# A change to a kernel

A Trainium2 kernel in Tile for eight cores. Each change is traced through the code before it is run; then its result is given, and at the end why.

## The inputs

From the reference program:

~~~python
D_MODEL = 4096
BATCH = 1
SEQ = 256
DEPTH = 1
HEAD_DIM = 128
N_HEADS = D_MODEL // HEAD_DIM
N_HEADS_A = N_HEADS // 2
N_HEADS_B = N_HEADS - N_HEADS_A
D_A = N_HEADS_A * HEAD_DIM
D_B = N_HEADS_B * HEAD_DIM
D_MIX = D_A + D_B
DILATED_PATTERNS = ((128, 1), (512, 4), (2048, 16))
Q_BLOCK = 128
NSA_KV_HEADS = 2
NSA_GROUP = N_HEADS_B // NSA_KV_HEADS
D_KV_B = NSA_KV_HEADS * HEAD_DIM
CMP_BLOCK = 32
CMP_STRIDE = 16
CMP_HIDDEN = 2 * HEAD_DIM
SLC_BLOCK = 64
SLC_TOP = 16
SLC_LOCAL = 2
WIN_B = 512
NORM_EPS = 1e-6
kernel_name = 'hybrid_dilated_nsa_block'
_drawn_inputs = setup_float32
def setup_float32(seed: int = 0) -> dict:
    key = jax.random.key(0)
    ks = jax.random.split(key, 14)
    d_in = sum(_in_widths())
    f = CMP_BLOCK * HEAD_DIM
    nrm = jax.random.normal
    return {
        'x': nrm(ks[0], (BATCH, SEQ, D_MODEL), jnp.float32),
        'norm_g': 1.0 + 0.02 * nrm(ks[1], (DEPTH, D_MODEL), jnp.float32),
        'w_in': nrm(ks[2], (DEPTH, D_MODEL, d_in), jnp.float32) * D_MODEL ** -0.5,
        'cmp_k_pe': 0.1 * nrm(ks[3], (DEPTH, CMP_BLOCK, HEAD_DIM), jnp.float32),
        'cmp_k_w1': nrm(ks[4], (DEPTH, f, CMP_HIDDEN), jnp.float32) * f ** -0.5,
        'cmp_k_w2': nrm(ks[5], (DEPTH, CMP_HIDDEN, HEAD_DIM), jnp.float32) * CMP_HIDDEN ** -0.5,
        'cmp_v_pe': 0.1 * nrm(ks[6], (DEPTH, CMP_BLOCK, HEAD_DIM), jnp.float32),
        'cmp_v_w1': nrm(ks[7], (DEPTH, f, CMP_HIDDEN), jnp.float32) * f ** -0.5,
        'cmp_v_w2': nrm(ks[8], (DEPTH, CMP_HIDDEN, HEAD_DIM), jnp.float32) * CMP_HIDDEN ** -0.5,
        'out_g_a': 1.0 + 0.02 * nrm(ks[9], (DEPTH, D_A), jnp.float32),
        'out_g_b': 1.0 + 0.02 * nrm(ks[10], (DEPTH, D_B), jnp.float32),
        'w_out': nrm(ks[11], (DEPTH, D_MIX, D_MODEL), jnp.float32) * D_MIX ** -0.5,
        'final_g': 1.0 + 0.02 * nrm(ks[12], (D_MODEL,), jnp.float32),
    }
def setup_float32(seed=0):
    import zlib
    import numpy as np
    out = dict(_drawn_inputs(seed))
    spreads = {}
    factors = {'norm_g': 3.205,
     'cmp_k_pe': 8.0,
     'out_g_a': 30.867,
     'out_g_b': 32.096,
     'final_g': 8.297,
     'cmp_v_pe': 5.465}
    for name, (base, spread) in spreads.items():
        noise = np.random.default_rng([zlib.crc32(name.encode()), seed]).standard_normal(out[name].shape)
        drawn = base * np.exp(spread * noise) if base else spread * noise
        out[name] = jnp.asarray(drawn.astype(out[name].dtype))
    for name, factor in factors.items():
        out[name] = (out[name] * factor).astype(out[name].dtype)
    return out
def setup_inputs():
    return {k: jnp.asarray(v).astype(jnp.bfloat16) for k, v in setup_float32(0).items()}
~~~

## The kernel

This version passes the check below.

~~~python
import math
import numpy as np
import concourse.bass as bass
from concourse import mybir
from concourse.libnrt import PhysicalAddress, get_dma_mask_from_physical, logical_to_physical_core_id
F32 = mybir.dt.float32
BF16 = mybir.dt.bfloat16
ALU = mybir.AluOpType
ACT = mybir.ActivationFunctionType
AX = mybir.AxisListType
ET = mybir.EngineType
NEG = -1.0e30
EPS = 1e-6
QA, KA, VA, ZA, QB, KV, ZB, GB = 0, 2048, 4096, 6144, 8192, 10240, 11776, 13824
CORES = ("core_a", "core_b", "hbm")
def input_shard_spec():
    return {
        "x": (None, None, CORES),
        "norm_g": (None, CORES),
        "cmp_k_pe": (None, CORES, None),
        "cmp_k_w1": (None, CORES, None),
        "cmp_v_pe": (None, CORES, None),
        "cmp_v_w1": (None, CORES, None),
        "out_g_a": (None, CORES),
        "out_g_b": (None, CORES),
        "w_out": (None, None, CORES),
        "final_g": (CORES,),
    }
def _slopes():
    sl = (2.0 ** (-8.0 * np.arange(1, 17) / 16)).astype(np.float32).reshape(8, 1, 2)
    return np.ascontiguousarray(np.broadcast_to(sl, (8, 128, 2)))
def kernel(tc, ins, outs):
    nc = tc.nc
    x, w_in, w_out, out = ins["x"], ins["w_in"], ins["w_out"], outs[0]
    sl_np = _slopes()
    sl_d = nc.inline_tensor(sl_np, name="slope_const")
    pe_, dve, act, pool, sp = nc.tensor, nc.vector, nc.scalar, nc.gpsimd, nc.sync
    groups = [list(range(8))]
    with (
        tc.sbuf_pool(name="sb", bufs=1) as sb,
        tc.sbuf_pool(name="wp", bufs=33) as wp,
        tc.sbuf_pool(name="tmp", bufs=3) as tp,
        tc.psum_pool(name="ps", bufs=8) as pp,
        tc.manual_schedule(),
    ):
        def bank(dt=F32):
            t = pp.tile([128, 512 if dt == F32 else 1024], dt, name="bank", tag="bank")
            return t
        xn = sb.tile([128, 2, 512], BF16, name="xn")
        ng = sb.tile([128, 4], BF16, name="ng")
        x_s = [sb.tile([128, 130 if p == 3 else 128], F32, name=f"x_s{p}") for p in range(4)]
        x_all = [sb.tile([128, 8, 130 if p == 3 else 128], F32, name=f"x_all{p}") for p in range(4)]
        idf = sb.tile([128, 128], F32, name="idf")
        idb = sb.tile([128, 128], BF16, name="idb")
        onesb = sb.tile([128, 128], BF16, name="onesb")
        rows = sb.tile([128, 128], BF16, name="rows")
        hg = sb.tile([128, 4, 128], BF16, name="hg")
        pc = sb.tile([128, 4, 128], BF16, name="pc")
        cols = sb.tile([128, 12], F32, name="cols")
        mA = sb.tile([128, 384], F32, name="mA")
        mC = sb.tile([128, 2, 15], F32, name="mC")
        cend = sb.tile([128, 2, 15], F32, name="cend")
        rvis = sb.tile([128, 2], F32, name="rvis")
        slp = sb.tile([128, 2], F32, name="slp")
        jrow = sb.tile([128, 384], F32, name="jrow")
        mB = sb.tile([128, 384], F32, name="mB")
        biasA = sb.tile([128, 2, 384], F32, name="biasA")
        biasB = sb.tile([128, 2, 384], F32, name="biasB")
        biasC = sb.tile([128, 2, 30], F32, name="biasC")
        warm = sb.tile([128, 512], BF16, name="warm")
        rr = sb.tile([128, 2], F32, name="rr")
        mhalf = sb.tile([128, 2], F32, name="mhalf")
        R = sb.tile([128, 256], F32, name="R")
        gates = sb.tile([128, 2, 6], F32, name="gates")
        w1 = sb.tile([128, 2, 4, 256], BF16, name="w1")
        w2 = sb.tile([128, 2, 2, 128], BF16, name="w2")
        gfin = sb.tile([128, 512], BF16, name="gfin")
        kv_s = sb.tile([128, 2, 192], BF16, name="kv_s")
        kv_all = sb.tile([128, 2, 1536], BF16, name="kv_all")
        kvg = sb.tile([128, 2, 4, 128], BF16, name="kvg")
        kwT = sb.tile([128, 2, 256], BF16, name="kwT")
        cT = sb.tile([128, 2, 2, 272], BF16, name="cT")
        rl = sb.tile([128, 2, 4, 30], BF16, name="rl")
        h_s = sb.tile([128, 120], F32, name="h_s")
        h_all = sb.tile([128, 8, 120], F32, name="h_all")
        kcmpT = sb.tile([128, 15], BF16, name="kcmpT")
        vcmp = sb.tile([128, 128], BF16, name="vcmp")
        qbT = sb.tile([128, 2, 256], BF16, name="qbT")
        qaT = sb.tile([128, 2, 256], BF16, name="qaT")
        kaT = sb.tile([128, 2, 256], BF16, name="kaT")
        va = sb.tile([128, 2, 256], BF16, name="va")
        I32 = mybir.dt.int32
        cntA, dist, dmod = biasA[:, 1, :], biasA[:, 0, :].bitcast(I32), biasB[:].bitcast(I32)
        oT = sb.tile([128, 2, 256], F32, name="oT")
        hitA = oT[:].rearrange("p a c -> p (a c)")[:, 0:384]
        y_s = [sb.tile([128, 130], F32, name=f"y_s{i}") for i in range(4)]
        y_all = [sb.tile([128, 8, 130], F32, name=f"y_all{i}") for i in range(4)]
        rab = sb.tile([128, 2, 2], F32, name="rab")
        tmpo = sb.tile([128, 2, 512], F32, name="tmpo")
        u_all = [sb.tile([128, 8, 259], F32, name=f"u_all{i}") for i in range(2)]
        shared = [t[:] for t in x_all] + [kv_all[:], h_all[:]] + [t[:] for t in y_all] + [t[:] for t in u_all]
        with tc.collective(replica_groups=groups, shared_outs=shared, sems=15) as cc:
            dve.memset(warm[:], 0.0)
            dve.memset(rows[:], 0.0)
            pool.memset(idf[:], 1.0)
            pool.affine_select(out=idf[:], in_=idf[:], pattern=[[-1, 128]], compare_op=ALU.is_equal,
                               fill=0.0, base=0, channel_multiplier=1)
            pool.tensor_copy(idb[:], idf[:])
            def after(inst, first, reason):
                tc.add_manual_dep(
                    inst.ins, first.ins.name,
                    mybir.DependencyInfo(mybir.DependencyClass.Sync, mybir.DependencyReason.DATA),
                    reason=reason)
            last = []
            DEPTH = 4
            def dma(out_ap, in_ap, paced=True):
                d = sp.dma_start(out=out_ap, in_=in_ap)
                if paced:
                    if len(last) >= DEPTH:
                        after(d, last[-DEPTH], "pace")
                    last.append(d)
                return d
            def kslice(t, i):
                return t.rearrange("(r q p) c -> q p r c", q=4, p=128)[i // 2, :, 4 * (i % 2):4 * (i % 2) + 4, :]
            def wtile():
                return wp.tile([128, 4, 262], BF16, name="wc", tag="wc")
            def wload(c0, i):
                t = wtile()
                dma(t[:, :, 0:256], kslice(w_in[0, :, bass.ds(c0, 256)], i))
                return t
            apid = act.partition_id()
            sp.dma_start(out=xn[:, :, 0:128], in_=x[0, :, 0:128].rearrange("(t p) c -> p t c", p=128))
            sp.dma_start(out=ng[:], in_=ins["norm_g"][0, :].rearrange("(k p) -> p k", p=128))
            sp.dma_start(out=xn[:, :, 128:512], in_=x[0, :, 128:512].rearrange("(t p) c -> p t c", p=128))
            pid = sp.partition_id()
            vpid = dve.partition_id()
            first = {ET.SP: sp.snap((8 - pid) >> 3)}
            vhalf = nc.s_assert_within(vpid >> 2, 0, 1, skip_runtime_bounds_check_because="core index is below 8")
            p256 = sp.snap(pid * 256)
            p192 = sp.snap(pid * 192 + (KV - 64))
            wA = [[wtile()], [], [], []]
            last.append(act.dma_start(out=wA[0][0][:, :, 0:256],
                                      in_=kslice(w_in[0, :, bass.ds(act.snap(apid * 256 + VA), 256)], 0)))
            qb0 = wtile()
            act.dma_start(out=qb0[:, 0:2, 0:256],
                          in_=kslice(w_in[0, :, bass.ds(act.snap(apid * 256 + QB), 256)], 0)[:, 0:2, :])
            act.dma_start(out=rows[0:2, :], in_=ins["out_g_a"][0, :].rearrange("(k p) -> k p", p=128))
            act.dma_start(out=rows[2:4, :], in_=ins["out_g_b"][0, :].rearrange("(k p) -> k p", p=128))
            act.dma_start(out=rows[4:8, :], in_=ins["cmp_k_pe"][0, :, :])
            act.dma_start(out=rows[8:12, :], in_=ins["cmp_v_pe"][0, :, :])
            wbank = bank()
            def warmup(n):
                for _ in range(n):
                    pe_.matmul(wbank[:], warm[:, 0:128], warm[:], start=True, stop=True)
            warmup(4)
            def xpiece(p):
                tx = bank(BF16)
                for tt in range(2):
                    pe_.transpose(tx[:, tt * 128:(tt + 1) * 128], xn[:, tt, p * 128:(p + 1) * 128], idb[:])
                return dve.tensor_tensor(out=x_s[p][:, 0:128].bitcast(BF16), in0=tx[:, 0:256],
                                         in1=ng[:, p:p + 1].to_broadcast([128, 256]), op=ALU.mult)
            ev0 = xpiece(0)
            warmup(1)
            for p in range(1, 4):
                xpiece(p)
            warmup(3)
            for tt in range(2):
                junk = tp.tile([128, 512], BF16, name="junk", tag="junk")
                act.activation(out=junk[:], in_=xn[:, tt, :], func=ACT.Square,
                               accum_out=x_s[3][:, 128 + tt:129 + tt])
            def bcast(i, dst, src, pat, dep=None):
                inc = cc.remote_dma_broadcast_einops(dst, src, remote_sem=cc.sems[i], repeat=pat)
                if dep is not None:
                    after(cc.last_trigger, dep, "order on the DMA engines")
                cc.wait_inc(cc.sems[i], inc, acquire=[dst])
            for i in range(8):
                for a, c0 in enumerate((p256 + VA, p256 + QB, p256 + KA, p256 + QA)):
                    if i or a > 0:
                        if i == 0 and a == 1:
                            dma(qb0[:, 2:4, 0:256], kslice(w_in[0, :, bass.ds(c0, 256)], 0)[:, 2:4, :])
                            after(last[-1], ev0, "after the first piece")
                            wA[a].append(qb0)
                        else:
                            wA[a].append(wload(c0, i))
                        if i == 4 and a == 1:
                            dma(slp[:], sl_d[bass.ds(pid, 1), :, :].rearrange("o p c -> p (o c)"), False)
            def consts_0():
                pool.memset(onesb[:], 1.0)
                pool.memset(mhalf[:], -0.5)
                pool.memset(hg[:], 0.0)
                pool.memset(pc[:], 0.0)
                pool.iota(jrow[:, 0:128], pattern=[[1, 128]], base=0, channel_multiplier=0,
                          allow_small_or_imprecise_dtypes=True)
                pool.iota(jrow[:, 128:384], pattern=[[1, 256]], base=0, channel_multiplier=0,
                          allow_small_or_imprecise_dtypes=True)
                pool.memset(mB[:], 0.0)
                pool.affine_select(out=mB[:, 0:128], in_=mB[:, 0:128], pattern=[[-1, 128]],
                                   compare_op=ALU.is_ge, fill=NEG, base=0, channel_multiplier=1)
                pool.affine_select(out=mB[:, 128:384], in_=mB[:, 128:384], pattern=[[-1, 256]],
                                   compare_op=ALU.is_ge, fill=NEG, base=128, channel_multiplier=1)
                pool.iota(dist[:, 0:128], pattern=[[-1, 128]], base=1024, channel_multiplier=1)
                pool.iota(dist[:, 128:384], pattern=[[-1, 256]], base=1024 + 128, channel_multiplier=1)
                pool.iota(cend[:], pattern=[[0, 2], [16, 15]], base=31, channel_multiplier=0,
                          allow_small_or_imprecise_dtypes=True)
                pool.memset(mC[:], 0.0)
                pool.affine_select(out=mC[:], in_=mC[:], pattern=[[128, 2], [-16, 15]], compare_op=ALU.is_ge, fill=NEG,
                                   base=-31, channel_multiplier=1)
                pool.memset(rvis[:], 1.0)
                pool.affine_select(out=rvis[:], in_=rvis[:], pattern=[[128, 2]], compare_op=ALU.is_ge, fill=0.0,
                                   base=-31, channel_multiplier=1)
            def xcast(p):
                bcast(p, x_all[p][:], x_s[p][:], "R p c -> S p R c", last_x[(0, 3, 11, 18)[p]] if p else None)
            last_x = list(last)
            xcast(0)
            consts_0()
            seqs = {"kv": [], "zb": [], "za": []}
            g0 = sp.snap(pid * 6 + GB)
            for i in range(8):
                seqs["kv"].append(wload(p192, i))
                dma(seqs["kv"][i][:, :, 256:262], kslice(w_in[0, :, bass.ds(g0, 6)], i), False)
            dma(w2[:, 0], ins["cmp_k_w2"][0].rearrange("(i p) c -> p i c", p=128))
            dma(w1[:, 0], ins["cmp_k_w1"][0].rearrange("(i p) c -> p i c", p=128))
            dma(w1[:, 1], ins["cmp_v_w1"][0].rearrange("(i p) c -> p i c", p=128))
            for nm, off in (("za", ZA), ("zb", ZB)):
                for i in range(8):
                    seqs[nm].append(wload(p256 + off, i))
                    if nm == "za" and i == 3:
                        dma(w2[:, 1], ins["cmp_v_w2"][0].rearrange("(i p) c -> p i c", p=128))
            wo = []
            korder = [(br, h, r) for br in range(2) for h in range(2) for r in range(8)]
            for n in range(16):
                br, h, r = korder[2 * n]
                t = wtile()
                src = w_out[0, br * 2048:(br + 1) * 2048, :].rearrange("(r h p) c -> h p r c", h=2, p=128)
                dma(t[:].rearrange("p a b -> p (a b)")[:, 0:1024].rearrange("p (a b) -> p a b", a=2),
                    src[h, :, r:r + 2, :])
                wo.append(t)
                if n == 3:
                    dma(gfin[:], ins["final_g"][:].partition_broadcast(128))
            def xk(kt, lo=0, n=256):
                return x_all[kt // 8][:, kt % 8, lo // 2:(lo + n) // 2].bitcast(BF16)
            vap, qbp, kap, qap = ([bank(), bank()] for _ in range(4))
            def rms_scale(dst, src, n):
                dve.tensor_scalar(out=dst, in0=src, scalar1=1.0 / n, scalar2=EPS, op0=ALU.mult, op1=ALU.add)
                pool.tensor_tensor(out=dst, in0=dst, in1=mhalf[:, 0:dst.shape[1]], op=ALU.pow)
            diag = sb.tile([128, 2, 2, 128], BF16, name="diag")
            rhl = sb.tile([128, 2, 2], F32, name="rhl")
            rhb = sb.tile([128, 2], BF16, name="rhb")
            SC = 128.0 ** -0.5
            for i in range(8):
                for j in range(4):
                    for tt in range(2):
                        pe_.matmul(vap[tt][:, 0:256], xk(4 * i + j, tt * 128, 128), wA[0][i][:, j, 0:256],
                                   start=(4 * i + j == 0), stop=(4 * i + j == 31))
                if i == 1:
                    dve.tensor_scalar(out=cntA, in0=dist, scalar1=1024.0 + 128.0, scalar2=None, op0=ALU.is_le)
                    for n, m in enumerate((3, 15)):
                        dve.tensor_scalar(out=dmod[:, n, :], in0=dist, scalar1=m, scalar2=None, op0=ALU.bitwise_and)
                        dve.tensor_scalar(out=hitA, in0=dmod[:, n, :], scalar1=0.0, scalar2=None, op0=ALU.is_equal)
                        dve.tensor_tensor(out=cntA, in0=cntA, in1=hitA, op=ALU.add)
                    dve.tensor_scalar(out=mA[:], in0=cntA, scalar1=0.5, scalar2=NEG, op0=ALU.is_lt, op1=ALU.mult)
                    dve.tensor_tensor(out=mA[:], in0=mA[:], in1=mB[:], op=ALU.add)
                    for edge, step in ((1.5, math.log(2.0)), (2.5, math.log(1.5))):
                        dve.tensor_scalar(out=hitA, in0=cntA, scalar1=edge, scalar2=step, op0=ALU.is_gt, op1=ALU.mult)
                        dve.tensor_tensor(out=mA[:], in0=mA[:], in1=hitA, op=ALU.add)
                for a, dst in ((1, qbp), (2, kap), (3, qap)):
                    if i == 7 and a == 3:
                        rp = bank()
                        for tt in range(2):
                            for p in range(2):
                                pe_.matmul(rp[:, tt * 128:(tt + 1) * 128], onesb[:], diag[:, p, tt, :],
                                           start=(p == 0), stop=(p == 1))
                    for j in range(4):
                        for h in range(2):
                            pe_.matmul(dst[h][:, 0:256], wA[a][i][:, j, h * 128:(h + 1) * 128], xk(4 * i + j),
                                       start=(4 * i + j == 0), stop=(4 * i + j == 31))
                    if i == 0 and a == 2:
                        tpc = bank(BF16)
                        pe_.transpose(tpc[:, 0:128], rows[:], idb[:])
                        dve.tensor_copy(cols[:], tpc[:, 0:12])
                        dve.tensor_scalar(out=cols[:, 0:4], in0=cols[:, 0:4], scalar1=0.5, scalar2=None, op0=ALU.mult)
                        for p in range(1, 4):
                            xcast(p)
                            if p == 1:
                                for t in u_all:
                                    pool.memset(t[:], 0.0)
                    if i == 6 and a == 1:
                        dve.tensor_reduce(out=rr[:], in_=x_all[3][:, :, 128:130].rearrange("p r t -> p t r"),
                                          axis=AX.X, op=ALU.add)
                        rms_scale(rr[:], rr[:], 4096.0)
                        dve.tensor_copy(rhb[:], rr[:])
                        dve.tensor_copy(rhl[:, 0, :], rhb[:])
                        dve.tensor_tensor(out=rhl[:, 1, :], in0=rr[:], in1=rhl[:, 0, :], op=ALU.subtract)
                        for p in range(2):
                            for tt in range(2):
                                dve.tensor_scalar(out=diag[:, p, tt, :], in0=idb[:], scalar1=rhl[:, p, tt:tt + 1],
                                                  scalar2=None, op0=ALU.mult)
                        for h in range(2):
                            dve.scalar_tensor_tensor(out=biasB[:, h, :], in0=jrow[:], scalar=slp[:, h:h + 1], in1=mB[:],
                                                     op0=ALU.mult, op1=ALU.add)
                            dve.scalar_tensor_tensor(out=biasA[:, h, :], in0=jrow[:], scalar=slp[:, h:h + 1], in1=mA[:],
                                                     op0=ALU.mult, op1=ALU.add)
                            dve.scalar_tensor_tensor(out=biasC[:, h, :], in0=cend[:].rearrange("p t c -> p (t c)"), scalar=slp[:, h:h + 1],
                                                 in1=mC[:].rearrange("p t c -> p (t c)"), op0=ALU.mult, op1=ALU.add)
                    if i == 7 and a == 1:
                        for tt in range(2):
                            act.activation(out=va[:, tt, :], in_=vap[tt][:, 0:256], func=ACT.Copy, scale=rr[:, tt:tt + 1])
            dve.tensor_copy(R[:], rp[:, 0:256])
            for h in range(2):
                for dst, src, sc in ((qaT, qap, SC), (kaT, kap, 1.0)):
                    dve.scalar_tensor_tensor(out=dst[:, h, :], in0=src[h][:, 0:256], scalar=sc, in1=R[:],
                                             op0=ALU.mult, op1=ALU.mult)
            for h in range(2):
                dve.scalar_tensor_tensor(out=qbT[:, h, :], in0=qbp[h][:, 0:256], scalar=SC, in1=R[:],
                                         op0=ALU.mult, op1=ALU.mult)
            kvp = []
            def kv_k(i):
                for tt in range(2) if i == 0 else ():
                    kvp.append(bank())
                for kt in range(4 * i, 4 * i + 4):
                    for tt in range(2):
                        pe_.matmul(kvp[tt][:, 0:198], xk(kt, tt * 128, 128), seqs["kv"][i][:, kt % 4, 64:262],
                                   start=(kt == 0), stop=(kt == 31))
            def z_k(nm, box, *chunks):
                for i in chunks:
                    for h in range(2) if i == 0 else ():
                        box[h] = bank()
                    for kt in range(4 * i, 4 * i + 4):
                        for h in range(2):
                            pe_.matmul(box[h][:, 0:256], seqs[nm][i][:, kt % 4, h * 128:(h + 1) * 128],
                                       xk(kt), start=(kt == 0), stop=(kt == 31))
            def s_stage(qT, kT):
                ps = bank()
                pe_.matmul(ps[:, 0:128], qT[:, 0:128], kT[:, 0:128], start=True, stop=True)
                pe_.matmul(ps[:, 128:384], qT[:, 128:256], kT, start=True, stop=True)
                return ps
            def m_stage(ps, bias):
                m = tp.tile([128, 8], F32, name="mm", tag="mm", bufs=7)
                e = tp.tile([128, 384], BF16, name="ee", tag="ee", bufs=6)
                for i, (lo, hi) in enumerate(((0, 128), (128, 384))):
                    t = tp.tile([128, 256], F32, name="sc", tag="sc", bufs=4)
                    dve.tensor_tensor_reduce(out=t[:, 0:hi - lo], in0=ps[:, lo:hi], in1=bias[:, lo:hi], scale=-1.0,
                                             scalar=3.0e38, op0=ALU.add, op1=ALU.min, accum_out=m[:, i:i + 1])
                    act.activation(out=e[:, lo:hi], in_=t[:, 0:hi - lo], func=ACT.Exp, bias=m[:, i:i + 1], scale=-1.0,
                                   accum_out=m[:, 2 + i:3 + i])
                return e, m
            def g_stage(em, gate):
                e, m = em
                p = tp.tile([128, 384], BF16, name="pt", tag="pt", bufs=6)
                dve.reciprocal(out=m[:, 4:6], in_=m[:, 2:4])
                for i, (lo, hi) in enumerate(((0, 128), (128, 384))):
                    if gate is None:
                        dve.tensor_scalar(out=p[:, lo:hi], in0=e[:, lo:hi], scalar1=m[:, 4 + i:5 + i], scalar2=None,
                                          op0=ALU.mult)
                    else:
                        dve.tensor_scalar(out=p[:, lo:hi], in0=e[:, lo:hi], scalar1=m[:, 4 + i:5 + i], scalar2=gate(i),
                                          op0=ALU.mult, op1=ALU.mult)
                return p
            def t_stage(p):
                t = bank(BF16)
                for i in range(3):
                    dst = (0, 1, 2)[i]
                    pe_.transpose(t[:, dst * 128:(dst + 1) * 128], p[:, i * 128:(i + 1) * 128], idb[:])
                pT = tp.tile([128, 384], BF16, name="pT", tag="pT", bufs=6)
                act.activation(out=pT[:], in_=t[:, 0:384], func=ACT.Copy)
                return pT
            def pv_stage(po, pT, v0, v1, first, lastp):
                pe_.matmul(po[:, 0:256], v0, pT[:, 0:256], start=first, stop=False, skip_group_check=True)
                pe_.matmul(po[:, 128:256], v1, pT[:, 256:384], start=False, stop=lastp, skip_group_check=True)
            zab, zbb = {}, {}
            gr = sb.tile([128, 2, 6], F32, name="gr")
            def finish_o(idx, po):
                if idx < 2:
                    dve.tensor_copy(oT[:, idx, :], po[:, 0:256])
                sq = tp.tile([128, 256], BF16, name="sq", tag="sq", bufs=2)
                act.activation(out=sq[:], in_=po[:, 0:256], func=ACT.Square)
                return sq
            def ss_stage(idx, sq):
                s = bank()
                for tt in range(2):
                    pe_.matmul(s[:, tt:tt + 1], sq[:, tt * 128:(tt + 1) * 128], onesb[:, 0:1], start=True, stop=True)
                dve.tensor_copy(y_s[idx][:, 128:130], s[:, 0:2])
            def z_act(box, h):
                zs = tp.tile([128, 256], F32, name="zs", tag="zs", bufs=2)
                dve.tensor_tensor(out=zs[:], in0=box[h][:, 0:256], in1=R[:], op=ALU.mult)
                th = tp.tile([128, 256], F32, name="th", tag="th", bufs=2)
                act.activation(out=th[:], in_=zs[:], func=ACT.Tanh, scale=0.5)
                return zs, th
            def z_out(idx, zt, o, eng):
                zs, th = zt
                y, gcol = y_s[idx][:, 0:128].bitcast(BF16), cols[:, idx:idx + 1]
                if eng is dve:
                    dve.scalar_tensor_tensor(out=th[:], in0=th[:], scalar=1.0, in1=zs[:], op0=ALU.add, op1=ALU.mult)
                    dve.scalar_tensor_tensor(out=y, in0=o, scalar=gcol, in1=th[:], op0=ALU.mult, op1=ALU.mult)
                else:
                    eng.tensor_scalar(out=th[:], in0=th[:], scalar1=1.0, scalar2=gcol, op0=ALU.add, op1=ALU.mult)
                    eng.tensor_tensor(out=th[:], in0=th[:], in1=zs[:], op=ALU.mult)
                    eng.tensor_tensor(out=y, in0=th[:], in1=o, op=ALU.mult)
                bcast(6 + idx, y_all[idx][:], y_s[idx][:], "R p c -> S p R c")
            def pv_b(psT, pwT, pcT):
                po = bank()
                pv_stage(po, psT, kvg[:, 0, 1, :], kvg[:, 1, 1, :], True, False)
                pv_stage(po, pwT, kvg[:, 0, 3, :], kvg[:, 1, 3, :], False, False)
                pe_.matmul(po[:, 0:256], vcmp[:], pcT, start=False, stop=True, skip_group_check=True)
                return po
            def c_stage():
                ps = bank()
                for h in range(2):
                    for tt in range(2):
                        pe_.matmul(ps[:, (2 * h + tt) * 15:(2 * h + tt) * 15 + 15], qbT[:, h, tt * 128:(tt + 1) * 128],
                                   kcmpT[:], start=True, stop=True)
                t = sb.tile([128, 4, 15], F32, name="tc")
                mc = sb.tile([128, 3, 4], F32, name="mc")
                ec = sb.tile([128, 4, 15], F32, name="ec")
                dve.tensor_tensor(out=t[:].rearrange("p a c -> p (a c)"), in0=ps[:, 0:60],
                                  in1=biasC[:].rearrange("p h c -> p (h c)"), op=ALU.add)
                dve.tensor_reduce(out=mc[:, 0, :], in_=t[:], axis=AX.X, op=ALU.max)
                dve.tensor_tensor(out=t[:], in0=t[:], in1=mc[:, 0, :].unsqueeze(2).to_broadcast([128, 4, 15]),
                                  op=ALU.subtract)
                act.activation(out=ec[:], in_=t[:], func=ACT.Exp)
                dve.tensor_reduce(out=mc[:, 1, :], in_=ec[:], axis=AX.X, op=ALU.add)
                dve.reciprocal(out=mc[:, 2, :], in_=mc[:, 1, :])
                dve.tensor_tensor(out=mc[:, 2, :].rearrange("p (h t) -> p h t", h=2),
                                  in0=mc[:, 2, :].rearrange("p (h t) -> p h t", h=2),
                                  in1=gates[:].rearrange("p t (h b) -> p h t b", h=2)[:, :, :, 0], op=ALU.mult)
                dve.tensor_tensor(out=pc[:, :, 0:15], in0=ec[:], in1=mc[:, 2, :].unsqueeze(2).to_broadcast([128, 4, 15]),
                                  op=ALU.mult)
                return pc
            def ct_stage(pc):
                t = bank(BF16)
                for i in range(4):
                    pe_.transpose(t[:, i * 128:(i + 1) * 128], pc[:, i, :], idb[:])
                pcT = sb.tile([128, 512], BF16, name="pcT")
                act.activation(out=pcT[:], in_=t[:, 0:512], func=ACT.Copy)
                return pcT
            gate = lambda h, b: (lambda tt: gates[:, tt, h * 3 + b:h * 3 + b + 1])
            kv_k(0)
            kv_k(1)
            sa0 = s_stage(qaT[:, 0, :], kaT[:, 0, :])
            ea0 = m_stage(sa0, biasA[:, 0])
            kv_k(2)
            kv_k(3)
            sa1 = s_stage(qaT[:, 1, :], kaT[:, 1, :])
            ea1 = m_stage(sa1, biasA[:, 1])
            pa0 = g_stage(ea0, None)
            for i in range(4, 8):
                kv_k(i)
            pa1 = g_stage(ea1, None)
            for tt in range(2):
                act.activation(out=kv_s[:, tt, :], in_=kvp[tt][:, 0:192], func=ACT.Copy, scale=rr[:, tt:tt + 1])
                dve.tensor_scalar(out=gr[:, tt, :], in0=kvp[tt][:, 192:198], scalar1=rr[:, tt:tt + 1],
                                  scalar2=None, op0=ALU.mult)
            bcast(4, kv_all[:].rearrange("p a (r c) -> p a r c", r=8), kv_s[:], "R p a c -> S p a R c")
            act.activation(out=gates[:], in_=gr[:], func=ACT.Tanh, scale=0.5)
            dve.tensor_scalar(out=gates[:], in0=gates[:], scalar1=0.5, scalar2=0.5, op0=ALU.mult, op1=ALU.add)
            g0v = gates[:].rearrange("p t (h b) -> p t h b", h=2)[:, :, :, 0]
            dve.tensor_tensor(out=g0v, in0=g0v, in1=rvis[:].unsqueeze(2).to_broadcast([128, 2, 2]), op=ALU.mult)
            z_k("za", zab, 0)
            pa0T = t_stage(pa0)
            pa1T = t_stage(pa1)
            z_k("za", zab, 1)
            po = bank()
            pv_stage(po, pa0T, va[:, 0, 0:128], va[:, 1, 0:128], True, True)
            sqa0 = finish_o(0, po)
            z_k("za", zab, 2)
            po = bank()
            pv_stage(po, pa1T, va[:, 0, 128:256], va[:, 1, 128:256], True, True)
            sqa1 = finish_o(1, po)
            z_k("za", zab, 3)
            vgrp = dve.snap(vhalf * 128)
            kvv = kv_all[:].rearrange("p t (i c) -> p t i c", c=256)
            for tt in range(2):
                dve.tensor_copy(kvg[:, tt], kvv[:, tt, 2:6, bass.ds(vgrp, 128)])
            tk2 = bank(BF16)
            for a, c in ((0, 0), (1, 2)):
                for tt in range(2):
                    pe_.transpose(tk2[:, a * 256 + tt * 128:a * 256 + (tt + 1) * 128], kvg[:, tt, c, :], idb[:])
            act.activation(out=kwT[:].rearrange("p a t -> p (a t)"), in_=tk2[:, 0:512], func=ACT.Copy)
            tkv = [bank(BF16), bank(BF16)]
            for kvi in range(2):
                for g in range(2):
                    for tt in range(2):
                        c0 = kvi * 256 + g * 128
                        pe_.transpose(tkv[kvi][:, g * 256 + tt * 128:g * 256 + (tt + 1) * 128],
                                      kv_all[:, tt, c0:c0 + 128], idb[:])
            dve.tensor_copy(cT[:, 0, :, 0:256], tkv[0][:, 0:512].rearrange("p (g t) -> p g t", g=2))
            act.activation(out=cT[:, 1, :, 0:256], in_=tkv[1][:, 0:512].rearrange("p (g t) -> p g t", g=2), func=ACT.Copy)
            vl = dve.snap(vpid * 4)
            for kvi in range(2):
                dve.tensor_tensor(out=rl[:, kvi].rearrange("p i (g c) -> p g i c", g=2),
                                  in0=cT[:, kvi, :, bass.ds(vl, 240)].rearrange("p g (c s) -> p g s c", s=16)[:, :, 0:4, :],
                                  in1=cols[:, 4 + kvi * 4:8 + kvi * 4].unsqueeze(1).unsqueeze(3).to_broadcast([128, 2, 4, 15]),
                                  op=ALU.add)
            z_k("za", zab, 4)
            ss0 = s_stage(qbT[:, 0, :], kwT[:, 0, :])
            es0 = m_stage(ss0, biasB[:, 0])
            hp = bank()
            for kvi in range(2):
                for half in range(2):
                    o0 = (kvi * 2 + half) * 30
                    for i in range(4):
                        pe_.matmul(hp[:, o0:o0 + 30], w1[:, kvi, i, half * 128:(half + 1) * 128], rl[:, kvi, i, :],
                                   start=(i == 0), stop=(i == 3))
            dve.tensor_copy(h_s[:], hp[:, 0:120])
            bcast(5, h_all[:], h_s[:], "R p c -> S p R c")
            ss_stage(0, sqa0)
            ss_stage(1, sqa1)
            sw0 = s_stage(qbT[:, 0, :], kwT[:, 1, :])
            ew0 = m_stage(sw0, biasB[:, 0])
            z_k("za", zab, 5)
            ss1 = s_stage(qbT[:, 1, :], kwT[:, 0, :])
            es1 = m_stage(ss1, biasB[:, 1])
            sw1 = s_stage(qbT[:, 1, :], kwT[:, 1, :])
            ew1 = m_stage(sw1, biasB[:, 1])
            z_k("za", zab, 6, 7)
            hh = sb.tile([128, 4, 15], F32, name="hh")
            vg15 = dve.snap(vhalf * 15)
            dve.tensor_reduce(out=hh[:], in_=h_all[:].rearrange("p r (a c) -> p a c r", a=4)[:, :, bass.ds(vg15, 15), :],
                              axis=AX.X, op=ALU.add)
            h2 = sb.tile([128, 4, 15], F32, name="h2")
            dve.tensor_tensor(out=h2[:], in0=hh[:], in1=hh[:], op=ALU.mult)
            dve.tensor_scalar(out=h2[:], in0=h2[:], scalar1=0.044715, scalar2=1.0, op0=ALU.mult, op1=ALU.add)
            dve.tensor_tensor(out=h2[:], in0=h2[:], in1=hh[:], op=ALU.mult)
            act.activation(out=h2[:], in_=h2[:], func=ACT.Tanh, scale=0.7978845608028654)
            ps0 = g_stage(es0, gate(0, 1))
            dve.scalar_tensor_tensor(out=hg[:, :, 0:15], in0=h2[:], scalar=1.0, in1=hh[:], op0=ALU.add, op1=ALU.mult)
            pw0 = g_stage(ew0, gate(0, 2))
            zt0 = z_act(zab, 0)
            zt1 = z_act(zab, 1)
            z_out(0, zt0, oT[:, 0, :], pool)
            z_out(1, zt1, oT[:, 1, :], pool)
            z_k("zb", zbb, 0)
            z_k("zb", zbb, 1)
            cp = bank()
            for half in range(2):
                pe_.matmul(cp[:, 0:15], w2[:, 0, half, :], hg[:, half, 0:15], start=(half == 0), stop=(half == 1))
            for half in range(2):
                pe_.matmul(cp[:, 128:256], hg[:, 2 + half, :], w2[:, 1, half, :], start=(half == 0), stop=(half == 1))
            dve.tensor_scalar(out=kcmpT[:], in0=cp[:, 0:15], scalar1=0.5, scalar2=None, op0=ALU.mult)
            dve.tensor_scalar(out=vcmp[:], in0=cp[:, 128:256], scalar1=0.5, scalar2=None, op0=ALU.mult)
            ps1 = g_stage(es1, gate(1, 1))
            pw1 = g_stage(ew1, gate(1, 2))
            ps0T = t_stage(ps0)
            pw0T = t_stage(pw0)
            z_k("zb", zbb, 2)
            pc = c_stage()
            z_k("zb", zbb, 3)
            ps1T = t_stage(ps1)
            pw1T = t_stage(pw1)
            z_k("zb", zbb, 4)
            z_k("zb", zbb, 5)
            pcT = ct_stage(pc)
            z_k("zb", zbb, 6)
            pb0 = pv_b(ps0T, pw0T, pcT[:, 0:256])
            sqb0 = finish_o(2, pb0)
            pb1 = pv_b(ps1T, pw1T, pcT[:, 256:512])
            sqb1 = finish_o(3, pb1)
            z_k("zb", zbb, 7)
            ss_stage(2, sqb0)
            ss_stage(3, sqb1)
            zt2 = z_act(zbb, 0)
            zt3 = z_act(zbb, 1)
            z_out(2, zt2, pb0[:, 0:256], dve)
            z_out(3, zt3, pb1[:, 0:256], dve)
            def branch_scale(br):
                s4 = tp.tile([128, 2, 2], F32, name="s4", tag="s4", bufs=2)
                for h in range(2):
                    v = y_all[br * 2 + h][:, :, 128:130]
                    dve.tensor_reduce(out=s4[:, h, :], in_=v.rearrange("p r t -> p t r"), axis=AX.X, op=ALU.add)
                dve.tensor_tensor(out=rab[:, br, :], in0=s4[:, 0, :], in1=s4[:, 1, :], op=ALU.add)
                rms_scale(rab[:, br, :], rab[:, br, :], 2048.0)
            def oproj(br, outs_, hs=(0, 1)):
                for h in hs:
                    for r in range(8):
                        n = (br * 2 + h) * 8 + r
                        wt = wo[n // 2][:].rearrange("p a b -> p (a b)")[:, (n % 2) * 512:(n % 2) * 512 + 512]
                        for tt, dst, lo, hi in outs_:
                            pe_.matmul(dst[:, 0:hi - lo], y_all[br * 2 + h][:, r, tt * 64:(tt + 1) * 64].bitcast(BF16),
                                       wt[:, lo:hi], start=(h == 0 and r == 0), stop=(h == 1 and r == 7))
            cuts = ((0, 0, 256), (0, 256, 512), (1, 160, 384), (1, 0, 160), (1, 384, 512))
            sent = (slice(1, 130), slice(130, 259), slice(82, 194), slice(0, 82), slice(194, 259))
            ssc = (1, 258, 0, 1, 258)
            def span(i):
                return (*cuts[i], sent[i], ssc[i])
            def to_rank0(items):
                for arm in tc.SwitchCoreId([ET.Pool]):
                    rank = arm.logical % 8
                    root = PhysicalAddress.from_phys(
                        logical_to_physical_core_id(arm.logical - rank, arm.node_id_4), node_id=arm.node_id_4)
                    for i in items if rank else ():
                        tt, lo, hi, sl, c = span(i)
                        cc.remote_dma(u_all[tt][:, rank, sl], u_all[tt][:, 0, sl], remote_sem=cc.sems[10 + i], pid=root.pnc,
                                      routing_id=root.rid,
                                      dma_engine_mask=get_dma_mask_from_physical(arm.pa.phys, root.phys))
                    if rank == 0:
                        for i in items:
                            tt, lo, hi, sl, c = span(i)
                            inc = 0
                            for k in range(1, 8):
                                peer = logical_to_physical_core_id(arm.logical + k, arm.node_id_4)
                                inc += bin(get_dma_mask_from_physical(peer, root.phys)).count("1")
                            cc.wait_inc(cc.sems[10 + i], inc, acquire=[u_all[tt][:, 1:, sl]])
            us = {}
            def mix(i):
                tt, lo, hi, sl, c = span(i)
                n = hi - lo
                u = us[i] = tp.tile([128, 512], F32, name="u", tag="u", bufs=2)
                dve.scalar_tensor_tensor(out=u[:, 0:n], in0=accb[i][:, 0:n], scalar=rab[:, 1, tt:tt + 1],
                                         in1=tmpo[:, tt, lo:hi], op0=ALU.mult, op1=ALU.add)
            def square(i):
                tt, lo, hi, sl, c = span(i)
                n = hi - lo
                junk = tp.tile([128, 512], BF16, name="junk", tag="junk")
                act.activation(out=junk[:, 0:n], in_=us[i][:, 0:n], func=ACT.Square, accum_out=u_all[tt][:, 0, c:c + 1])
            def gain(i, eng=dve):
                tt, lo, hi, sl, c = span(i)
                eng.tensor_tensor(out=u_all[tt][:, 0, 2 + lo // 2:2 + hi // 2].bitcast(BF16), in0=us[i][:, 0:hi - lo],
                                  in1=gfin[:, lo:hi], op=ALU.mult)
            def tail1(i):
                mix(i)
                square(i)
                gain(i)
            epst = sb.tile([128, 1], F32, name="epst")
            rt = sb.tile([128, 2, 4], F32, name="rt")
            def ss_sum(dst, tt, c, n):
                dve.tensor_reduce(out=dst, in_=u_all[tt][:, :, c:c + n], axis=AX.XY, op=ALU.add)
            def pre(tt):
                ss_sum(rt[:, tt, 0:1], tt, 0, 2)
                dve.tensor_scalar(out=rt[:, tt, 0:1], in0=rt[:, tt, 0:1], scalar1=1.0 / 4096.0, scalar2=EPS,
                                  op0=ALU.mult, op1=ALU.add)
            def root(tt):
                ss_sum(rt[:, tt, 1:2], tt, 258, 1)
                act.activation(out=rt[:, tt, 2:3], in_=rt[:, tt, 1:2], func=ACT.Sqrt, scale=1.0 / 4096.0,
                               bias=rt[:, tt, 0:1])
            def recip(tt):
                dve.reciprocal(out=rt[:, tt, 3:4], in_=rt[:, tt, 2:3])
            def put(tt, r0, n=2, on_act=False):
                v = u_all[tt][:, r0:r0 + n, 2:258].bitcast(BF16)
                if on_act:
                    act.activation(out=v, in_=v, func=ACT.Copy, scale=rt[:, tt, 3:4])
                else:
                    dve.tensor_scalar(out=v, in0=v, scalar1=rt[:, tt, 3:4], scalar2=None, op0=ALU.mult)
                stores.append((out[0, tt * 128:(tt + 1) * 128, :].rearrange("p (r c) -> p r c", r=8)[:, r0:r0 + n, :], v))
            stores = []
            acca = [bank(), bank()]
            accb = [bank() for _ in range(5)]
            def part(i, hs=(0, 1)):
                tt, lo, hi = cuts[i]
                oproj(1, ((tt, accb[i], lo, hi),), hs)
            def plus_x(tt):
                dve.scalar_tensor_tensor(out=tmpo[:, tt, :], in0=acca[tt][:], scalar=rab[:, 0, tt:tt + 1],
                                         in1=xn[:, tt, :], op0=ALU.mult, op1=ALU.add)
            oproj(0, ((0, acca[0], 0, 512), (1, acca[1], 0, 512)))
            branch_scale(0)
            plus_x(0)
            dve.memset(epst[:], EPS)
            act.activation(out=rt[:, 0, 0:1], in_=epst[:], func=ACT.Sqrt)
            branch_scale(1)
            plus_x(1)
            part(0, (0,))
            part(1, (0,))
            part(0, (1,))
            tail1(0)
            part(1, (1,))
            tail1(1)
            to_rank0((0, 1))
            pre(0)
            part(2)
            mix(2)
            square(2)
            gain(2, pool)
            part(3)
            mix(3)
            root(0)
            square(3)
            gain(3)
            recip(0)
            put(0, 7, 1)
            put(0, 6, 1, on_act=True)
            part(4)
            tail1(4)
            to_rank0((2, 3, 4))
            put(0, 4)
            put(0, 2, on_act=True)
            put(0, 0)
            pre(1)
            root(1)
            recip(1)
            put(1, 7, 1)
            put(1, 5, 2)
            put(1, 3, on_act=True)
            put(1, 0, 3)
            for arm in tc.Switch(first, 2):
                if arm == 1:
                    for dst, src in stores:
                        sp.dma_start(out=dst, in_=src)
~~~

## The check

Each version is built for the chip and then run in the instruction-level simulator with its race detector on. The run must end, and the outputs must be finite and agree with the reference within bounds. A version can fail by a data race, a semaphore race, a deadlock, NaN or inf, wrong values, a read of memory that it has not written, or a refusal by the build. The simulator fills memory that was never written with NaN and refuses most reads of bytes that still belong to an earlier tile. Tile gives a tile its slot at its first write; tiles of one tag take their slots in the order in which the code first writes them, while other ready work may be reordered; a deadlock over slots is found when the kernel is built.

## Change 1, to the kernel above

~~~diff
--- before.py
+++ after.py
@@ -74,7 +74,11 @@
         gates = sb.tile([128, 2, 6], F32, name="gates")
         w1 = sb.tile([128, 2, 4, 256], BF16, name="w1")
         w2 = sb.tile([128, 2, 2, 128], BF16, name="w2")
+        gfr = sb.tile([128, 512], BF16, name="gfr")
         gfin = sb.tile([128, 512], BF16, name="gfin")
+        gin = sb.tile([128, 4, 48], BF16, name="gin")
+        g_s = sb.tile([128, 8, 12], F32, name="g_s")
+        g_all = sb.tile([128, 8, 12], F32, name="g_all")
         kv_s = sb.tile([128, 2, 192], BF16, name="kv_s")
         kv_all = sb.tile([128, 2, 1536], BF16, name="kv_all")
         kvg = sb.tile([128, 2, 4, 128], BF16, name="kvg")
@@ -98,8 +102,8 @@
         rab = sb.tile([128, 2, 2], F32, name="rab")
         tmpo = sb.tile([128, 2, 512], F32, name="tmpo")
         u_all = [sb.tile([128, 8, 259], F32, name=f"u_all{i}") for i in range(2)]
-        shared = [t[:] for t in x_all] + [kv_all[:], h_all[:]] + [t[:] for t in y_all] + [t[:] for t in u_all]
-        with tc.collective(replica_groups=groups, shared_outs=shared, sems=15) as cc:
+        shared = [t[:] for t in x_all] + [kv_all[:], h_all[:], g_all[:]] + [t[:] for t in y_all] + [t[:] for t in u_all]
+        with tc.collective(replica_groups=groups, shared_outs=shared, sems=16) as cc:
             dve.memset(warm[:], 0.0)
             dve.memset(rows[:], 0.0)
             pool.memset(idf[:], 1.0)
@@ -136,6 +140,7 @@
             vpid = dve.partition_id()
             first = {ET.SP: sp.snap((8 - pid) >> 3)}
             vhalf = nc.s_assert_within(vpid >> 2, 0, 1, skip_runtime_bounds_check_because="core index is below 8")
+            p512 = sp.snap(pid * 512)
             p256 = sp.snap(pid * 256)
             p192 = sp.snap(pid * 192 + (KV - 64))
             wA = [[wtile()], [], [], []]
@@ -184,10 +189,13 @@
                             wA[a].append(wload(c0, i))
                         if i == 4 and a == 1:
                             dma(slp[:], sl_d[bass.ds(pid, 1), :, :].rearrange("o p c -> p (o c)"), False)
+                        if i == 1 and a == 0:
+                            dma(gin[:], w_in[0, bass.ds(p512, 512), GB:GB + 48].rearrange("(q p) c -> p q c", p=128), False)
             def consts_0():
                 pool.memset(onesb[:], 1.0)
                 pool.memset(mhalf[:], -0.5)
                 pool.memset(hg[:], 0.0)
+                pool.memset(gfr[:], 0.0)
                 pool.memset(pc[:], 0.0)
                 pool.iota(jrow[:, 0:128], pattern=[[1, 128]], base=0, channel_multiplier=0,
                           allow_small_or_imprecise_dtypes=True)
@@ -214,18 +222,16 @@
             xcast(0)
             consts_0()
             seqs = {"kv": [], "zb": [], "za": []}
-            g0 = sp.snap(pid * 6 + GB)
             for i in range(8):
                 seqs["kv"].append(wload(p192, i))
-                dma(seqs["kv"][i][:, :, 256:262], kslice(w_in[0, :, bass.ds(g0, 6)], i), False)
-            dma(w2[:, 0], ins["cmp_k_w2"][0].rearrange("(i p) c -> p i c", p=128))
+            dma(w2[:, 0], ins["cmp_k_w2"][0].rearrange("(p i) c -> p i c", i=2))
             dma(w1[:, 0], ins["cmp_k_w1"][0].rearrange("(i p) c -> p i c", p=128))
             dma(w1[:, 1], ins["cmp_v_w1"][0].rearrange("(i p) c -> p i c", p=128))
             for nm, off in (("za", ZA), ("zb", ZB)):
                 for i in range(8):
                     seqs[nm].append(wload(p256 + off, i))
                     if nm == "za" and i == 3:
-                        dma(w2[:, 1], ins["cmp_v_w2"][0].rearrange("(i p) c -> p i c", p=128))
+                        dma(w2[:, 1], ins["cmp_v_w2"][0].rearrange("(p i) c -> p i c", i=2))
             wo = []
             korder = [(br, h, r) for br in range(2) for h in range(2) for r in range(8)]
             for n in range(16):
@@ -236,7 +242,7 @@
                     src[h, :, r:r + 2, :])
                 wo.append(t)
                 if n == 3:
-                    dma(gfin[:], ins["final_g"][:].partition_broadcast(128))
+                    dma(gfr[0:128:32, :], ins["final_g"][:].partition_broadcast(4))
             def xk(kt, lo=0, n=256):
                 return x_all[kt // 8][:, kt % 8, lo // 2:(lo + n) // 2].bitcast(BF16)
             vap, qbp, kap, qap = ([bank(), bank()] for _ in range(4))
@@ -266,6 +272,7 @@
                 for a, dst in ((1, qbp), (2, kap), (3, qap)):
                     if i == 7 and a == 3:
                         rp = bank()
+                        pe_.matmul(rp[:, 256:268], rows[:], idb[:, 0:12], start=True, stop=True)
                         for tt in range(2):
                             for p in range(2):
                                 pe_.matmul(rp[:, tt * 128:(tt + 1) * 128], onesb[:], diag[:, p, tt, :],
@@ -275,15 +282,19 @@
                             pe_.matmul(dst[h][:, 0:256], wA[a][i][:, j, h * 128:(h + 1) * 128], xk(4 * i + j),
                                        start=(4 * i + j == 0), stop=(4 * i + j == 31))
                     if i == 0 and a == 2:
-                        tpc = bank(BF16)
-                        pe_.transpose(tpc[:, 0:128], rows[:], idb[:])
-                        dve.tensor_copy(cols[:], tpc[:, 0:12])
-                        dve.tensor_scalar(out=cols[:, 0:4], in0=cols[:, 0:4], scalar1=0.5, scalar2=None, op0=ALU.mult)
                         for p in range(1, 4):
                             xcast(p)
                             if p == 1:
                                 for t in u_all:
                                     pool.memset(t[:], 0.0)
+                        act.activation(out=g_s[:].bitcast(BF16).rearrange("p s (q c) -> p s q c", q=4),
+                                       in_=gin[:].rearrange("p q (s c) -> p s q c", s=8), func=ACT.Copy)
+                        inc = cc.remote_dma_broadcast_einops(g_all[:], g_s[:], remote_sem=cc.sems[15],
+                                                             rearrange="R p S f -> S p R f")
+                        cc.wait_inc(cc.sems[15], inc, acquire=[g_all[:]])
+                        for n in range(8):
+                            pool.tensor_copy(seqs["kv"][n][:, :, 256:262],
+                                             g_all[:, 4 * (n % 2):4 * (n % 2) + 4, 3 * (n // 2):3 * (n // 2) + 3].bitcast(BF16))
                     if i == 6 and a == 1:
                         dve.tensor_reduce(out=rr[:], in_=x_all[3][:, :, 128:130].rearrange("p r t -> p t r"),
                                           axis=AX.X, op=ALU.add)
@@ -313,6 +324,8 @@
             for h in range(2):
                 dve.scalar_tensor_tensor(out=qbT[:, h, :], in0=qbp[h][:, 0:256], scalar=SC, in1=R[:],
                                          op0=ALU.mult, op1=ALU.mult)
+            dve.tensor_scalar(out=cols[:, 0:4], in0=rp[:, 256:260], scalar1=0.5, scalar2=None, op0=ALU.mult)
+            dve.tensor_copy(cols[:, 4:12], rp[:, 260:268])
             kvp = []
             def kv_k(i):
                 for tt in range(2) if i == 0 else ():
@@ -499,7 +512,7 @@
                 for half in range(2):
                     o0 = (kvi * 2 + half) * 30
                     for i in range(4):
-                        pe_.matmul(hp[:, o0:o0 + 30], w1[:, kvi, i, half * 128:(half + 1) * 128], rl[:, kvi, i, :],
+                        pe_.matmul(hp[:, o0:o0 + 30], w1[:, kvi, i, half::2], rl[:, kvi, i, :],
                                    start=(i == 0), stop=(i == 3))
             dve.tensor_copy(h_s[:], hp[:, 0:120])
             bcast(5, h_all[:], h_s[:], "R p c -> S p R c")
@@ -651,6 +664,7 @@
                 dve.scalar_tensor_tensor(out=tmpo[:, tt, :], in0=acca[tt][:], scalar=rab[:, 0, tt:tt + 1],
                                          in1=xn[:, tt, :], op0=ALU.mult, op1=ALU.add)
             oproj(0, ((0, acca[0], 0, 512), (1, acca[1], 0, 512)))
+            dve.stream_shuffle(gfin[:], gfr[:], [0] * 32)
             branch_scale(0)
             plus_x(0)
             dve.memset(epst[:], EPS)
~~~

### Trace

1. Inventory, in diff order.
 - New SBUF tiles `gfr`, `gin`, `g_s`, `g_all`. `g_all` joins `shared`, and `sems` goes from 15 to 16.
 - New SP register `p512`. New unpaced DMA into `gin` at `i == 1 and a == 0`. New `pool.memset(gfr[:], 0.0)`.
 - The `g0` gate DMAs into `seqs["kv"][i][:, :, 256:262]` go. Both `w2` loads change row order.
 - `gfin` is no longer loaded by DMA; `gfr[0:128:32, :]` is.
 - The `tpc` bank and its transpose go. `rp[:, 256:268]` gets a matmul of `rows`, and `cols` is written after `qbT`.
 - At `i == 0, a == 2`: an ACT copy into `g_s`, a remote broadcast on `cc.sems[15]`, and eight Pool copies into the kv tiles.
 - `w1` is read with `half::2`. `dve.stream_shuffle` fills `gfin`.

2. Space. Do four more tiles fit? Growth is 1024 + 3·384 = 2176 bytes per partition.
 - `wp` is 33·2096 = 69168.
 - `tp` is junk 3072, mm 224, ee 4608, sc 4096, pt 4608, pT 4608, sq 1024, zs 2048, th 2048, s4 32, u 4096: 30464.
 - `sb` before the change adds to about 109398. The large ones are x_all 16448, y_all 16640, u_all 16576, kv_all 6144, w1 4096, tmpo 4096 and h_all 3840.
 - The sum is 209030, and 211206 after the change. Rounding each tile to 32 bytes adds about 1050 (528 of it from `wp`), giving about 212256.
 - The Trainium skill's SBUF page puts usable space near 208 KiB, or 212992. About 700 bytes remain. It fits, narrowly; any further reservation by the builder is not visible.

3. `gin`. `w_in` is not in `input_shard_spec`, so all 4096 rows are local. Rank 0 reads rows 0..511 and rank 7 reads 3584..4095. Columns GB..GB+47 are eight ranks of six gates, where the old code read `pid * 6 + GB`. In bounds, and `gin[p, q, c]` is row 512·rank + 128q + p.

4. Does the exchange place the gates properly?
 - `g_s[:].bitcast(BF16)` is [128, 8, 24], split as q=4, c=6. The source `"p q (s c) -> p s q c"` gives destination rank s its six columns.
 - `"R p S f -> S p R f"` delivers slice S of rank R into `g_all[:, R, :]` on rank S. Both tiles are [128, 8, 12].
 - The kv tile n needs what `kslice` gave: q = n//2, ranks 4·(n%2)..+3. For n=0 the copy reads ranks 0..3, fp32 columns 0..2 (q=0). For n=3 it reads ranks 4..7, columns 3..5 (q=1). For n=7, ranks 4..7, columns 9..11 (q=3).
 - Three fp32 words are six bf16, and the result is [128, 4, 6] on both sides. The indices agree, and a bf16 Copy on ACT is exact.

5. Are the Pool copies ordered with the slots? The 32 `wA` tiles and kv0 take 33 slots; kv1..kv7 reuse the first seven released. In write order these are the four tiles of i=0 and three of i=1. Could a Pool write hit a live `wA` tile? A `wA` tile is written only in `0:256` and read only in `h * 128` ranges of `0:256`, so columns 256:262 are untouched by the earlier tenant. The kv load itself writes `t[:, :, 0:256]`, disjoint from the copy, and is traced earlier. The reader in `kv_k`, `64:262`, depends on both writers through Tile.

6. Can Pool stall in a circle?
 - The copies wait for `g_all` from every rank and, at most, for PE to finish i=1.
 - PE in i=0 and i=1 reads `xk` with kt 0..7, which is `x_all[0]`, sent by `xcast(0)` before. `xcast(1..3)` is traced ahead of the copies.
 - Pool's next tensor work is `rms_scale` at `i == 6`, which PE needs first for `rp` at i=7.
 - ACT's copy waits for `gin`, whose DMA comes after i=1's first load on SP and needs no slot release. Each rank sends without first receiving gates. No cycle appears.

7. Semaphores. Earlier uses are 0..3, 4, 5, 6..9 and 10..14. Index 15 is used once, with one increment amount, and 16 are allocated. Closed.

8. `rows` through `rp`. `rows.T @ idb[:, 0:12]` gives out[p, k] = rows[k, p], the value the transpose gave, exactly, with all 128 rows initialised by `dve.memset(rows[:], 0.0)` and the DMAs.
 - Do the later `start=(p == 0)` matmuls in the same bank spoil columns 256:268? The PSUM page says such a matmul clears the written bits over the bank and leaves the data. Nothing accumulates onto 256:268 later.
 - The group at tt=0 closes before tt=1 starts, so its sum stands.

9. `cols` timing. Its new writes sit before `kv_k(0)`. First readers are `rl` (columns 4:12) and `z_out` (0:4), both later on the page. The 0.5 factor is kept on 0:4. `rp` lives a little longer, until DVE reads it after `qbT`; those DVE instructions wait only on matmuls already traced. At `rp`'s first write eight accumulators exist, and `vap` is released by the ACT copies at `i == 7 and a == 1`, so a bank is free.

10. Hidden permutation. `half::2` from 256 columns gives hidden 2m + half on partition m, for both kvi. `"(p i) c -> p i c"` with i=2 puts row 2p + half in `w2[p, ., half, :]`, for both loads. `hg[:, half]` and `hg[:, 2 + half]` meet those rows, so the sum over hidden units is unchanged. A stationary column step of 2 lies inside the step range that the TensorE page gives.

11. `gfin`. The DMA fills partitions 0, 32, 64 and 96 from `partition_broadcast(4)`; only dim 0 steps partitions. The Pool memset precedes it and overlaps it, so Tile orders the two and every byte is defined.
 - The mask `[0] * 32` copies partition 0 of each 32-partition group to its group, so all 128 hold `final_g`.
 - Readers are `gain`, on DVE and Pool, traced later. The DMA follows `wo` n=3, tile 60, needing 27 releases, all from `wA`, so DVE cannot block its own supplier.
 - The instruction has one SBUF input, so no quadrant clash arises.

12. Weighing. No fault follows from the printed lines. The riskiest new access is the Pool write into columns 256:262 of the recycled kv tiles; it closes on `wload` writing and earlier tenants using only `0:256`, and on the index check of step 4. The remaining doubt lies in the narrow SBUF margin and in builder acceptance of the `rearrange` form and the shuffle. The forecast is a pass.

Verdict before the run: it passes the check (chance of passing: 83 in 100).

### Result

The version passed the check.

## Why change 1 passed

A near version read memory that it had not written, or went out of bounds:

~~~text
concourse.bass_interp.WorkerFailure: Worker process crashed during simulation: 1 (exit code 1), 2 (exit code 1), 3 (exit code 1), 4 (exit code 1), 5 (exit code 1), 7 (exit code 1), 8 (exit code 1)
Worker 1 raised RuntimeError: Attempt to read data for sbuf tensor gfr_142 (id: 40) accessed memory that's partially uninitialized
(The other workers' errors are in this exception's `raised`, and on stderr.)
~~~

From that version to this one:

~~~diff
--- before.py
+++ after.py
@@ -196,4 +196,5 @@
                 pool.memset(mhalf[:], -0.5)
                 pool.memset(hg[:], 0.0)
+                pool.memset(gfr[:], 0.0)
                 pool.memset(pc[:], 0.0)
                 pool.iota(jrow[:, 0:128], pattern=[[1, 128]], base=0, channel_multiplier=0,
@@ -243,5 +244,4 @@
                 if n == 3:
                     dma(gfr[0:128:32, :], ins["final_g"][:].partition_broadcast(4))
-                    dve.stream_shuffle(gfin[:], gfr[:], [0] * 32)
             def xk(kt, lo=0, n=256):
                 return x_all[kt // 8][:, kt % 8, lo // 2:(lo + n) // 2].bitcast(BF16)
@@ -665,4 +665,5 @@
                                          in1=xn[:, tt, :], op0=ALU.mult, op1=ALU.add)
             oproj(0, ((0, acca[0], 0, 512), (1, acca[1], 0, 512)))
+            dve.stream_shuffle(gfin[:], gfr[:], [0] * 32)
             branch_scale(0)
             plus_x(0)
~~~

The place most easily broken is `dve.stream_shuffle(gfin[:], gfr[:], [0] * 32)`. Its operand is all of `gfr`, 128 partitions, while `dma(gfr[0:128:32, :], ...)` writes only partitions 0, 32, 64 and 96. The mask takes row 0 of each 32-partition group, so the other 124 rows do not reach `gfin`; the instruction still reads them.

`pool.memset(gfr[:], 0.0)` in `consts_0` keeps this right. It is traced before the DMA, the two overlap, and Tile orders memset, DMA and shuffle, so the four rows end with `final_g` and the rest with zero.

The near version lacked that line, and its message names the tile: `sbuf tensor gfr_142` "accessed memory that's partially uninitialized". The message shows the rule for such a read as the shuffle's: it counts over its whole access pattern, whether or not the values are used.

The other difference moves the shuffle from the weight-loading code to after `oproj(0, ...)`. That alone adds no writer of the 124 rows, so it could not have cleared the message; it probably spares DVE a long stall behind the DMA, which no run printed here shows. In the kernel before the change, `gfin` was filled on all 128 partitions by `partition_broadcast(128)`, so no row was left unwritten.

On a chip. No chip run of this version is shown, and a pass in the simulator leaves that open.

The trace in hindsight. The forecast was right. Step 11 decided it: the Pool memset defines every byte of `gfr` before the DMA and the shuffle.

Step 5 is false in saying a `wA` tile is "read only in `h * 128` ranges": the `vap` matmuls read `wA[0][i][:, j, 0:256]` whole. Columns 256:262 stay outside both forms, so its conclusion stands.

Step 2's sums recount exactly: 109398 + 69168 + 30464 = 209030, then 211206, and 212256 with rounding. The pass settles its open margin, and the builder's acceptance of `rearrange="R p S f -> S p R f"` and of the shuffle, which step 12 left open. Step 12 ranked the Pool gate copies as riskiest; the near version failed at `gfr` instead.

To carry over. When a full broadcast load is replaced by a load of a few partitions plus a shuffle, compare the partitions the shuffle's operand covers with those written, and look for an earlier fill of the rest, even where the mask discards them.
